# A change to a kernel

A Trainium2 kernel in raw Bass. Each change is traced through the code before it is run; then its result is given, and at the end why.

## The inputs

From the reference program:

~~~python
D_MODEL = 1024
BATCH = 1
SEQ = 256
DEPTH = 1
D_RNN = 1024
RNN_BLOCKS = 16
RNN_BW = D_RNN // RNN_BLOCKS
CONV_W = 4
LRU_C = 8.0
N_HEADS = 16
N_KV = 4
HEAD_DIM = 64
GROUP = N_HEADS // N_KV
WINDOW = 128
BLOCK_Q = 128
Q_DIM = N_HEADS * HEAD_DIM
KV_DIM = N_KV * HEAD_DIM
N_EXPERTS = 32
TOP_K = 4
D_FF = 1024
SWIGLU_LIMIT = 7.0
SWIGLU_ALPHA = 1.702
MOE_BLOCK = 128
EPS = 1e-6
SPLITS = (D_RNN, D_RNN, Q_DIM, KV_DIM, KV_DIM, D_MODEL, D_MODEL)
D_IN = sum(SPLITS)
DEPTH_2 = 2
N_MIXERS = 2
N_CONV_LAYERS = (DEPTH_2 + 1) // 2
N_ATTN_LAYERS = DEPTH_2 // 2
D_FF_2 = 2816
CONV_WIDTH = 3
N_HEADS_2 = D_MODEL // HEAD_DIM
DILATION_GROUPS = ((128, 1), (512, 4), (2048, 16))
N_GROUPS = len(DILATION_GROUPS)
BLOCK = 128
N_BUCKETS = 32
MAX_EXACT = N_BUCKETS // 2
MAX_DISTANCE = 2048
RMS_EPS = 1e-6
NEG_INF = -1e30
_drawn_inputs = setup_inputs
def setup_inputs(seed=0):
    out = dict(first_inputs(seed))
    for name, value in second_inputs(seed + 1).items():
        if name != "x":
            out[name + "_2"] = value
    return out
def setup_inputs(seed=0):
    import zlib
    import numpy as np
    out = dict(_drawn_inputs(seed))
    spreads = {}
    factors = {'norm_post_ffn': 2.717,
     'rg_b_a': 8.0,
     'rg_b_x': 5.773,
     'moe_b1': 5.608,
     'moe_b2': 6.661,
     'attn_q_gain_2': 8.0,
     'attn_k_gain_2': 8.0,
     'norm_ffn2_2': 2.806,
     'rel_bias_2': 2.982}
    for name, (base, spread) in spreads.items():
        noise = np.random.default_rng([zlib.crc32(name.encode()), seed]).standard_normal(out[name].shape)
        drawn = base * np.exp(spread * noise) if base else spread * noise
        out[name] = __import__('jax').numpy.asarray(drawn.astype(out[name].dtype))
    for name, factor in factors.items():
        out[name] = (out[name] * factor).astype(out[name].dtype)
    return out
~~~

## The kernel

This version passes the check below. Parts that the changes do not touch are left out, as marked.

~~~python
import math
from contextlib import contextmanager
import numpy as np
import concourse.bass as bass
from concourse import mybir
P = 128
D = 1024
S = 256
DC = D // P
TT = S // P
KV = 4
HEADS = 16
HD = 64
NE = 32
# ... lines 15 to 18 left out
SLOTS = 64
# ... lines 20 to 29 left out
COL = {}
NPAR = 0
for _name, _n in PARAMS:
    COL[_name] = NPAR
# ... lines 34 to 40 left out
    before = np.triu(np.ones((P, P), f), 1)
# ... lines 42 to 59 left out
        self.eng, self.sem, self.n = eng, sem, 0
# ... lines 61 to 67 left out
    def link(self, ins):
        self.mark(ins)
        self.wait()
# ... lines 71 to 80 left out
        self.n, self.tile, self.k0, self.kc, self.first, self.last = n, tile, k0, kc, first, last
# ... lines 82 to 96 left out
def block_program(nc, A, out, phases="ABCD"):
    f32, f32r, i32, u32 = mybir.dt.float32, mybir.dt.float32r, mybir.dt.int32, mybir.dt.uint32
    ALU, ACT, AX = mybir.AluOpType, mybir.ActivationFunctionType, mybir.AxisListType
    ds = bass.ds
    top = nc.sbuf_usable_end
    KB = 1024
# ... lines 103 to 112 left out
    PRM = r0("PRM", [NPAR])
    SM = r0("SM", [3 * P])
    IDENT, BEFORE, SLOT = (SM[:, i * P:(i + 1) * P] for i in range(3))
    MEAN = r0("MEAN", [P])
    ONE = r0("ONE", [P])
    EPSC = r0("EPSC", [1])
    XT = r0("XT", [DC, S])
    ADA = r0("ADA", [48])
    ADV = r0("ADV", [4, DC])
    RS = r0("RS", [S])
    SD = r0("SD", [S])
    LAMV = r0("LAMV", [6, DC])
    SINK = r0("SINK", [2, HEADS])
    STAT = r0("STAT", [8, 2])
    QKG = r0("QKG", [6])
    RSC = r0("RSC", [2, TT])
    QB = r0("QB", [DC])
    raw0 = r0.o
# ... lines 131 to 133 left out
    body0 = r0.o
    WS = r0("WS", [2, 32 * P], f32r)
    spare0 = r0.o
    SQ = Region(spare0)("SQ", [4, S])
    SSUM = Region(spare0 + 4 * KB)("SSUM", [S])
    CWIDE = Region(spare0 + 6 * KB)("CWIDE", [DC, 32])
    r0.o += 16 * KB
    hn0 = r0.o
    HN = r0("HN", [2, DC, S], f32r)
    HNH, HNL = HN[:, 0], HN[:, 1]
    work0 = r0.o
    PS = nc.alloc_psum_tensor("PS", [P, 8 * 512], f32)
    bank = [PS[:, b * 512:(b + 1) * 512] for b in range(8)]
    bias_rows = nc.dram_tensor("bias_rows", [N_GROUPS, HEADS, 384], f32, kind="Internal").ap()
    made = {}
    def sem(name):
        if name not in made:
            made[name] = nc.alloc_semaphore(name)
        return made[name]
# ... lines 153 to 274 left out
    def products(pe, L, x2, feed=None, after=None, defer=(0, 0), between=None, inside=None):
        fed = set()
        def chunk_of(u, k):
# ... lines 278 to 289 left out
            half = both[:, 0:S]
# ... lines 291 to 295 left out
            else:
# ... lines 297 to 299 left out
                half = half.rearrange("p (s n) -> p s n", s=2)
# ... lines 301 to 333 left out
    def add_half(dve, L, t, dst, scale=1.0):
# ... lines 335 to 347 left out
    act_f, vec = nc.scalar.activation, nc.vector
    TS, TTN, STT = vec.tensor_scalar, vec.tensor_tensor, vec.scalar_tensor_tensor
# ... lines 350 to 353 left out
    class Feed:
# ... lines 355 to 362 left out
            act.wait_ge(sem("added_x"), self.base + c + 1)
# ... lines 364 to 367 left out
        def dve_chunk(self, dve, c):
            dve.wait_ge(sem("hn_hi"), DC * self.h + c + 1)
            STT(HNL[:, c, :], XT[:, c, :], self.gain(c), HNH[:, c, :].bitcast(f32), ALU.mult, ALU.subtract).then_inc(sem("hn_lo"), 1)
# ... lines 371 to 382 left out
        def pe_mean(self, pe, columns=False):
            pe.wait_ge(sem("sq_summed"), DC * self.f + DC)
            if columns:
                for tt in range(TT):
                    nc.tensor.matmul(bank[7][:, tt:tt + 1], SSUM[:, tt * P:(tt + 1) * P], MEAN[:, 0:1], start=True,
                                     stop=True).then_inc(sem("column_mean"), 1)
            else:
                nc.tensor.matmul(bank[6][:, 0:S], MEAN[:, :], SSUM[:, :], start=True, stop=True).then_inc(sem("mean_done"), 1)
        def act_root(self, act):
            act.wait_ge(sem("mean_done"), self.k + 1)
            act_f(SD[:, :], bank[6][:, 0:S], ACT.Sqrt, bias=EPSC[:, 0:1]).then_inc(sem("root_done"), 1)
# ... lines 394 to 401 left out
    def setup_sp(sp):
        sp.dma_start(PRM[:, :], A["params"]).then_inc(sem("prm_loaded"), 16)
# ... lines 404 to 410 stand in the diff
        nc.gpsimd.memset(ONE[:, :], 1.0).then_inc(sem("filled"), 1)
        nc.gpsimd.memset(EPSC[:, :], EPS).then_inc(sem("filled"), 1)
        nc.gpsimd.memset(CWIDE[:, :, :], 0.0).then_inc(sem("filled"), 1)
# ... lines 414 to 420 stand in the diff
    def mixer():
        ra = Region(work0)
        XC = ra("XC", [DC, S])
        PROJ = ra("PROJ", [44, S])
        T1 = ra("T1", [DC, S])
        T2 = ra("T2", [DC, S])
        tables_at = ra.o
        KD = ra("KD", [KV, S])
        VT = ra("VT", [TT, KV * HD])
# ... lines 430 to 444 left out
        YR = Region(work0)("YR", [2, DC, S], f32r)
        YRH, YRL = YR[:, 0], YR[:, 1]
# ... lines 447 to 450 left out
        T3, GR, Q, K_, V_ = PROJ[:, 0:8, :], PROJ[:, 8:16, :], 16, 24, 26
# ... lines 452 to 462 left out
        def pool(pool):
            pool.dma_start(RB[0:BUCKETS + 1, :], A["rel_bias_x"]).then_inc(sem("rb_loaded"), 16)
            pool.dma_start(OH[0:BUCKETS + 1, :, :], A["onehot"].rearrange("b (g j) -> b g j", g=N_GROUPS)).then_inc(sem("rb_loaded"), 16)
            pool.wait_ge(sem("ada_mm"), ADA_FIRST - 1)
            pool.dma_start(BDA[:, :, :], A["bd_a"]).then_inc(sem("bd_loaded"), 16)
            pool.dma_start(BDX[:, :, :], A["bd_x"]).then_inc(sem("bd_loaded"), 16)
# ... lines 469 to 471 left out
            pool.dma_start(DIST[:, :], A["alibi"][:, HEADS - 1, :]).then_inc(sem("alibi_loaded"), 16)
# ... lines 473 to 477 left out
        def act(act):
            def table_rows(g):
                act.wait_ge(sem("rows_mm"), g + 1)
                act_f(RT[0:HEADS, g, :], bank[6][0:HEADS, 0:384], ACT.Copy).then_inc(sem("rows_ready"), 1)
# ... lines 482 to 491 stand in the diff
            row_of_ada(0)
            row_of_ada(1)
            act.wait_ge(sem("ada_ready"), 2)
            for c in range(DC):
                act.wait_ge(sem("scaled"), c + 1)
                act_f(HNH[:, c, :], T1[:, c, :], ACT.Identity, bias=ADA[:, c:c + 1], scale=ADV[:, 0, c:c + 1]).then_inc(sem("hn_hi"), 1)
            def gates(c):
                act.wait_ge(sem("gates_mm"), c + 1)
                b = bank[6 + c % 2]
                act_f(T1[:, c, :], b[:, 0:S], ACT.Sigmoid, bias=col("rg_b_a", c))
# ... lines 502 to 508 stand in the diff
                act_f(T1[:, c, :], T1[:, c, :], ACT.Tanh, scale=LAMV[:, 4, c:c + 1]).then_inc(sem("half_tanh"), 1)
            def exp(u):
# ... lines 511 to 513 left out
                act_f(ES[b][:, 0:n], ES[b][:, 0:n], ACT.Exp, bias=STAT[:, 0, b:b + 1],
                      accum_out=STAT[:, 1, b:b + 1]).then_inc(sem("a_exp"), 1)
                act_f(STAT[:, 2, b:b + 1], SINK[:, 0, x:x + 1], ACT.Exp,
                      bias=STAT[:, 0, b:b + 1]).then_inc(sem("a_sink"), 1)
            def behind(s):
# ... lines 519 to 523 left out
                    gates(s - 3)
                if 11 <= s < 15:
# ... lines 526 to 548 stand in the diff
                    act.wait_ge(sem("o_T"), m + 1)
                    act_f(YAH[:, m, :], bank[5][:, 0:S], ACT.Copy).then_inc(sem("ya_hi"), 1)
# ... lines 551 to 559 left out
            def round_merged(t):
                act.wait_ge(sem("merged"), t + 1)
                act_f(MGH[:, t, :], T1[:, t, :], ACT.Copy).then_inc(sem("mg_hi"), 1)
# ... lines 563 to 581 left out
            def square_out(t):
                act.wait_ge(evacuated, wout.t0 + t + 1)
                act_f(T2[:, t, :], T1[:, t, :], ACT.Square).then_inc(sem("post_sq"), 1)
            run_layer(act, win, hi_tile, work_win, behind)
            run_layer(act, wor, hi_tile, work_wor, lambda t: behind(win.T + t))
# ... lines 587 to 601 stand in the diff
                    pe.wait_ge(sem("rows_ready"), g)
                nc.tensor.matmul(bank[6][0:HEADS, 0:384], RB[0:BUCKETS + 1, g * HEADS:(g + 1) * HEADS],
                                 OH[0:BUCKETS + 1, g, :], start=True, stop=True).then_inc(sem("rows_mm"), 1)
            def ada(j):
# ... lines 606 to 610 left out
                for k in range(2):
                    for g in range(4):
                        last = nc.tensor.matmul(ada_bank(r)[32 * g:32 * g + 32, 0:S], CWIDE[:, 2 * q + k, :],
                                                w[:, k, S * g:S * (g + 1)], start=q == 0 and k == 0,
                                                stop=q == 3 and k == 1, tile_position=(0, 32 * g))
# ... lines 616 to 622 stand in the diff
            def gates(c):
# ... lines 624 to 630 left out
                nc.tensor.matmul(b[:, 0:S], BDA[:, c, :], XC[:, c, :], start=True, stop=True)
# ... lines 632 to 645 stand in the diff
                h = slice(64 * (x % 2), 64 * (x % 2) + 64)
# ... lines 647 to 653 left out
            def turn_keys(u):
# ... lines 655 to 661 stand in the diff
                    last = nc.tensor.transpose(bank[6][:, kb * P:(kb + 1) * P], ES[b][:, kb * P:(kb + 1) * P], IDENT)
# ... lines 663 to 701 left out
                ada(j)
# ... lines 703 to 725 stand in the diff
            o.link(TTN(z2, z, z, ALU.mult))
            o.link(vec.memset(pz, 1.0 / 17))
            for k in (15, 13, 11, 9, 7, 5, 3, 1):
                o.link(TTN(pz, pz, z2, ALU.mult))
                o.link(TS(pz, pz, 1.0 / k, None, ALU.add))
            o.link(STT(pz, pz, 2.0, z, ALU.mult, ALU.mult))
# ... lines 732 to 744 stand in the diff
                turned = ada_bank(r)[:, S:2 * S].rearrange("p (h g x) -> p g h x", h=2, g=4)[:, :, :, 0]
                ins = TTN(ADA[:, r * DC:(r + 1) * DC].rearrange("p (g h) -> p g h", g=4), turned,
                          PRM[:, COL["b_ada"] + r * DC:COL["b_ada"] + (r + 1) * DC].rearrange("p (g h) -> p g h", g=4), ALU.add)
# ... lines 748 to 757 left out
            vec.memset(STAT[:, 5, :], 0.0).then_inc(sem("ada_ready"), 1)
            for c in range(DC):
                o.link(TS(T2[:, c, :], T1[:, c, :], ADV[:, 0, c:c + 1], ADA[:, c:c + 1], ALU.mult, ALU.add))
                dve.wait_ge(sem("hn_hi"), c + 1)
                TTN(HNL[:, c, :], T2[:, c, :], HNH[:, c, :].bitcast(f32), ALU.subtract).then_inc(sem("hn_lo"), 1)
            def conv(c):
# ... lines 764 to 768 left out
                STT(y[:, 3:S], x[:, 0:S - 3], col("conv_w", c), y[:, 3:S], ALU.mult, ALU.add).then_inc(sem("conv_done"), 1)
            def peak(u):
# ... lines 771 to 783 left out
                TTN(m, m, SINK[:, 1, x:x + 1], ALU.min).then_inc(sem("a_max"), 1)
# ... lines 785 to 794 left out
            def out(u):
# ... lines 796 to 798 left out
                TS(OT[:, b, x * HD:(x + 1) * HD], bank[7][:, 0:HD], STAT[:, 4, b:b + 1], None, ALU.mult).then_inc(sem("a_out"), 1)
            def behind(s):
                if 1 <= s < 1 + DC:
                    conv(s - 1)
                if s == 12:
                    dve.wait_ge(sem("gates_out"), DC)
                    o.link(TTN(T2[:, :, :], T2[:, :, :], XC[:, :, :], ALU.mult))
                if s == 17:
                    dve.wait_ge(sem("rnn_act"), 1)
                    o.link(STT(T1[:, :, :], T3, 1.0, T1[:, :, :], ALU.add, ALU.mult))
# ... lines 809 to 817 stand in the diff
                    take_weights(s - FIRST - 1)
                if 0 <= s - FIRST - 2 < NU:
# ... lines 820 to 831 stand in the diff
                    if r != 3:
                        gain, plus = {2: ("norm_post_mix", 0.0), 4: ("norm_pre_ffn", 1.0), 5: ("norm_post_ffn", 0.0)}[r]
# ... lines 834 to 840 stand in the diff
                    TTN(YAL[:, m, :], bank[5][:, 0:S], YAH[:, m, :].bitcast(f32), ALU.subtract).then_inc(sem("ya_lo"), 1)
            def gate_rnn(t):
                g = PROJ[:, 28 + t, :]
                TTN(g, g, WT[:, t % 4, :], ALU.mult).then_inc(sem("wor_gated"), 1)
# ... lines 845 to 855 left out
            def lower_merged(t):
                dve.wait_ge(sem("mg_hi"), t + 1)
                TTN(MGL[:, t, :], T1[:, t, :], MGH[:, t, :].bitcast(f32), ALU.subtract).then_inc(sem("mg_lo"), 1)
            def work_woa(t):
# ... lines 860 to 866 left out
                TTN(T1[:, t, :], T1[:, t, :], PROJ[:, 28 + t, :], ALU.add).then_inc(sem("merged"), 1)
# ... lines 868 to 877 left out
            run_layer(dve, wor, lo_tile, work_wor, lambda t: behind(win.T + t), lambda t: ahead(win.T + t))
# ... lines 879 to 885 stand in the diff
                STT(XT[:, c, :], T1[:, c, :], ADV[:, 1, c:c + 1], XT[:, c, :], ALU.mult, ALU.add).then_inc(sem("x_ready"), 1)
# ... lines 887 to 893 stand in the diff
    UNROLLED = 4
    rw = Region(work0 + 32 * KB)
# ... lines 896 to 898 left out
    ACC = rw("ACC", [TT, D])
# ... lines 900 to 910 left out
    YE = rw("YE", [512])
    NBI = rw("NBI", [3 * NE], i32)
# ... lines 913 to 932 left out
    GSC = rs("GSC", [8])
    MSK = rs("MSK", [TT, NE])
    ONEH = rs("ONEH", [TT, NE])
    NBF = rs("NBF", [6, NE])
# ... lines 937 to 941 left out
    class Blocks:
# ... lines 943 to 945 left out
        def now(self):
            return self.eng.snap(self.reg, min_val=1, max_val=S // SLOTS * NE)
# ... lines 948 to 953 left out
    def expert_loads(sp):
        w1 = A["moe_w1"][0].rearrange("e (q p k) n -> e q p k n", q=4, p=P)
        w2 = A["moe_w2"][0].rearrange("e (q j p k) n -> e q p j (k n)", q=2, j=2, p=P)
        def load(e, g, i):
            w, q = (w1, i) if i < 4 else (w2, i - 4)
            src = w[e, q] if isinstance(e, int) else w[ds(e, 1), q].rearrange("a p k n -> (a p) k n")
            p = ring_place(g, i)[0]
            sp.dma_start(RING[p][:, :].rearrange("p (k n) -> p k n", k=2), src).then_inc(piece_loaded[p], 16)
# ... lines 962 to 986 stand in the diff
            if start < 2:
                f2 = second(e)
            for i in range(start, PIECES):
                if i < 2:
                    sp.wait_ge(sem("mm2_done"), f2 + i)
                else:
                    sp.wait_ge(sem("mm1_done"), f1 + (i - 2))
# ... lines 994 to 1000 left out
        sp.wait_ge(sem("mm2_done"), second(NE) + 1)
# ... lines 1002 to 1006 left out
    def experts():
        f = Feed.count
# ... lines 1009 to 1019 stand in the diff
                n = DC * f + c
# ... lines 1021 to 1027 left out
            nc.gpsimd.memset(ACC[:, :, :], 0.0).then_inc(sem("acc_ready"), 1)
        def act(act):
            for c in range(DC):
                n = DC * f + c
                act.wait_ge(sem("x_ready"), c + 1)
                act_f(H2F[:, c, :], XT[:, c, :], ACT.Copy, scale=ADV[:, 2, c:c + 1]).then_inc(sem("kept"), 1)
                if c >= 4:
                    act.wait_ge(sem("sq_summed"), n - 3)
                act_f(SQR[:, c % 4, :], XT[:, c, :], ACT.Square).then_inc(sem("sq_ready"), 1)
            act.wait_ge(sem("route_pe"), 2)
            act_f(RSC[:, 0, :], bank[7][:, 2 * NE:2 * NE + TT], ACT.Sqrt, bias=EPSC[:, 0:1]).then_inc(sem("h_root"), 1)
            for tt in range(TT):
# ... lines 1040 to 1042 left out
                act_f(EXL[:, tt, :], LG[:, tt, :], ACT.Exp, bias=GSC[:, tt:tt + 1]).then_inc(sem("top_exp"), 1)
            for m in range(4):
                act.wait_ge(sem("route_pe"), m + 3)
                act_f(H2K[:, m // 2, 512 * (m % 2):512 * (m % 2 + 1)].rearrange("p (q k x) -> p q x k", q=2, k=2),
                      bank[m][:, :].rearrange("p (q x k) -> p q x k", q=2, k=2), ACT.Copy,
                      scale=RSC[:, 1, m // 2:m // 2 + 1]).then_inc(sem("h_ready"), 1)
            act.wait_ge(sem("route_pe"), 9)
            act_f(PGT[:, :], bank[7][:, 0:S], ACT.Copy).then_inc(sem("pgt_ready"), 1)
# ... lines 1051 to 1060 stand in the diff
                              scale=1.702).then_inc(sem("sig_ready"), 1)
                    act.wait_ge(sem("comb_mm"), d * 4)
                    act.wait_ge(sem("pgt_mm"), d)
                    act_f(PGT[:, :], bank[6][:, 0:S], ACT.Copy).then_inc(sem("pgt_ready"), 1)
                    for j in range(2):
# ... lines 1066 to 1082 stand in the diff
                for h in range(2):
                    nc.tensor.matmul(bank[7][64 * h:64 * h + 64, 256 + 4 * k:260 + 4 * k], IDENT[:, k:P:2], ADA[:, 24 + h:32:2],
# ... lines 1085 to 1115 left out
            for tt in range(TT):
                last = nc.tensor.transpose(bank[7][:, tt * P:(tt + 1) * P], GAT[:, tt, :], IDENT)
# ... lines 1118 to 1123 stand in the diff
                pe.wait_ge(sem("pgt_ready"), d)
                for m in range(4):
                    tt, g = m // 2, m % 2
                    nc.tensor.matmul(bank[COMB[m]][:, :], PGT[64 * g:64 * g + 64, tt * P:(tt + 1) * P],
                                     YE[64 * g:64 * g + 64, :], start=True, stop=True).then_inc(sem("comb_mm"), 1)
            pe.wait_ge(sem("blocks_ready"), 1)
            pe.wait_ge(sem("b1_split"), 3)
            def expert(fours, g):
                e = fours * UNROLLED + g
                pe.wait_ge(sem("e_taken"), e + 1)
                with pe.Fori(0, blocks.of(e)):
# ... lines 1135 to 1144 left out
                    for q in range(4):
# ... lines 1146 to 1155 left out
                        last.then_inc(sem("mm1_done"), 1)
# ... lines 1157 to 1165 left out
                    for q in range(2):
# ... lines 1167 to 1175 left out
                        last.then_inc(sem("mm2_done"), 1)
                    blocks.end()
            with pe.Fori(0, NE // UNROLLED) as fours:
                for g in range(UNROLLED):
                    expert(fours, g)
# ... lines 1181 to 1193 stand in the diff
            vec.tensor_copy(RROW[0:1, :], bank[7][0:1, 0:NE]).then_inc(sem("row_taken"), 1)
            o.mark(vec.memset(GAT[:, :, :], 0.0))
            o.mark(vec.memset(NBF[0:1, 2, :], 1.0))
            dve.wait_ge(sem("router_row"), 2)
            o.mark(vec.tensor_copy(SH2[:, :].rearrange("p (q k) -> p k q", k=2), bank[7][:, 256:264].rearrange("p (k q) -> p k q", k=2)))
            TTN(RCON[:, :], bank[7][:, NE:2 * NE], RTB[:, :], ALU.add).then_inc(sem("row_taken"), 1)
# ... lines 1200 to 1210 left out
            for tt in range(TT):
                TS(GSC[:, tt:tt + 1], TOPV[:, tt, 0:1], -1.0, None, ALU.mult).then_inc(sem("top_ready"), 1)
# ... lines 1213 to 1233 left out
            o.link(TS(NBF[0:1, 1, :], cnt, float(SLOTS), 1.0, ALU.is_gt, ALU.add))
            for b in range(2, S // SLOTS):
# ... lines 1236 to 1242 stand in the diff
                    o.mark(STT(GAT[:, tt, half * SLOTS:half * SLOTS + NE], EXL[:, tt, :], GSC[:, 4 + tt:5 + tt], MSK[:, tt, :],
                               ALU.mult, ALU.mult))
            dve.wait_ge(sem("route_pe"), 8)
            o.mark(TTN(RANK[:, :, :], bank[6][:, 0:TT * NE].rearrange("p (t e) -> p t e", t=TT), ONEH[:, :, :], ALU.add))
            o.wait()
# ... lines 1248 to 1254 stand in the diff
                o.mark(vec.memset(HALVES[h, h], 1.0))
            for r in range(4):
                h = slice(r * NE, (r + 1) * NE)
                o.mark(vec.tensor_copy(PICK[h, :], IDENT[h, h]))
            dve.wait_ge(sem("b1_split"), 1)
            for r in (1, 3):
                low = slice(r * NE, (r + 1) * NE)
                TTN(B1S[low, :], B1[low, :], B1S[low, :].bitcast(f32), ALU.subtract).then_inc(sem("b1_split"), 1)
            o.wait()
            blocks = Blocks(dve, "dve")
            def add_sums(d):
                for m in range(4):
                    tt, g = m // 2, m % 2
                    dve.wait_ge(sem("comb_mm"), d * 4 + (m - 3))
                    a = ACC[:, tt, 512 * g:512 * (g + 1)]
                    TTN(a, a, bank[COMB[m]][:, :], ALU.add).then_inc(sem("added"), 1)
                dve.wait_ge(sem("added"), d * 4)
            with dve.Fori(0, NE) as e:
                vec.tensor_copy(RKE[:, :], RANK[:, :, ds(e, 1)].rearrange("p t a -> p (t a)"))
                vec.tensor_copy(GTE[:, :], GAT[:, :, ds(e, 1)].rearrange("p t a -> p (t a)"))
                TS(EH[:, :], HALVES[:, :], PICK[:, ds(e, 1)], None, ALU.mult).then_inc(sem("e_taken"), 1)
                dve.wait_ge(sem("e_taken"), e + 1)
                with dve.Fori(0, blocks.of(e)):
# ... lines 1278 to 1285 left out
                    TTN(XG[:, :, :], bank[4][:, :].rearrange("p (k s) -> p k s", k=DC),
                        SH2[:, :].rearrange("p (k a) -> p k a", a=1).to_broadcast([P, DC, SLOTS]), ALU.add).then_inc(sem("xg_ready"), 1)
                    pairs = PS[:, 0:1024].rearrange("p (n a) -> p n a", a=2)
                    halves = [slice(j * S, (j + 1) * S) for j in range(2)]
                    def clamp(j):
                        TS(GLU[:, halves[j]], pairs[:, halves[j], 0], 7.0, None, ALU.min).then_inc(sem("clamped"), 1)
                        TS(LIN[:, halves[j]], pairs[:, halves[j], 1], -7.0, 7.0, ALU.max, ALU.min).then_inc(sem("clamped"), 1)
                    def lin_times_glu(j):
                        dve.wait_ge(sem("clamped"), d * 4 + (2 * j - 2))
                        STT(LIN[:, halves[j]], LIN[:, halves[j]], 1.0, GLU[:, halves[j]], ALU.add, ALU.mult).then_inc(sem("lin_glu"), 1)
                    def times_sigmoid(j):
# ... lines 1297 to 1299 left out
                        TTN(AC[:, 2 * j:2 * j + 2, :].rearrange("p a b -> p b a"), lin, sig, ALU.mult).then_inc(sem("ac_ready"), 1)
# ... lines 1301 to 1303 left out
                    dve.wait_ge(sem("mm1_done"), d * 4)
# ... lines 1305 to 1308 left out
                    add_sums(d)
                    dve.wait_ge(sem("rk_next"), d)
                    dve.wait_ge(sem("pgt_mm"), d)
# ... lines 1312 to 1331 stand in the diff
        def __init__(self, L, DX, then, scale=1.0, rooted=True):
            self.L, self.DX, self.then, self.scale, self.rooted, self.base = L, DX, then, scale, rooted, updates["chunks"]
# ... lines 1334 to 1346 left out
        def dve(self, dve):
            def work(t):
# ... lines 1349 to 1353 left out
                TTN(XT[:, t, :], XT[:, t, :], d, ALU.add).then_inc(sem("added_x"), 1)
# ... lines 1355 to 1357 left out
        def pe(self, pe, x2, feed=None):
            products(pe, self.L, x2, feed=feed)
    ffn_count = [0]
    OPENING = (3, 6)
    def ffn(tag, norm, make_then):
# ... lines 1363 to 1368 left out
        gate, up, down = (by_name[f"{x}{tag}"] for x in ("gate", "up", "down"))
        then = make_then()
        update = Update(down, DX, then, 0.5)
# ... lines 1372 to 1376 left out
        def act(act):
            def silu(t):
                act.wait_ge(sem("rooted"), turn * FC + t + 1)
                act_f(GATE[:, t, :], GATE[:, t, :], ACT.Silu).then_inc(sem("gated"), 1)
# ... lines 1381 to 1386 left out
            def round_mid(t):
                act.wait_ge(sem("mid_mult"), turn * FC + t + 1)
                act_f(MIH[:, t, :], GATE[:, t, :], ACT.Copy).then_inc(sem("mid_hi"), 1)
# ... lines 1390 to 1395 left out
            run_layer(act, gate, hi_tile, work_gate)
            run_layer(act, up, hi_tile, work_up)
# ... lines 1398 to 1404 stand in the diff
            def work_gate(t):
                add_half(dve, gate, t, GATE[:, t, :])
                own_sum(dve, gate, t)
                if t == 0:
                    norm.dve_root(dve)
                TTN(GATE[:, t, :], GATE[:, t, :], RS[:, :], ALU.mult).then_inc(sem("rooted"), 1)
            def lower_mid(t):
                dve.wait_ge(sem("mid_hi"), turn * FC + t + 1)
                TTN(MIL[:, t, :], GATE[:, t, :], MIH[:, t, :].bitcast(f32), ALU.subtract).then_inc(sem("mid_done"), 1)
            def work_up(t):
# ... lines 1415 to 1417 left out
                TTN(GATE[:, t, :], GATE[:, t, :], UP[:, t % 4, :], ALU.mult).then_inc(sem("mid_mult"), 1)
# ... lines 1419 to 1425 left out
    def conv_mixer(norm, make_then):
# ... lines 1427 to 1429 left out
        B = rg("CB", [DC, S])
# ... lines 1431 to 1438 left out
        update = Update(co, DX, then)
# ... lines 1440 to 1517 left out
    def attention_mixer(norm, make_then):
# ... lines 1519 to 1534 left out
        update = Update(ao, DX, then, rooted=False)
# ... lines 1536 to 1724 left out
        def dve(dve):
# ... lines 1726 to 1766 left out
            def scale(c, i):
# ... lines 1768 to 1820 left out
    def feed_of(j, base):
        _, _, gain, row = steps[j]
        return Feed(lambda c: col(gain, row * DC + c), base, columns=steps[j][0] is attention_mixer)
    def run_steps():
        first = feed_of(0, updates["chunks"] - DC)
        def act(act):
            for c in range(DC):
# ... lines 1828 to 1834 stand in the diff
            made_feeds = []
# ... lines 1836 to 1839 left out
            norm = made_feeds[0]
    if steps:
        run_steps()
    def store(sp):
        if steps:
            for h in range(4):
                sp.wait_ge(sem("added_x"), updates["chunks"] - DC + 2 * h + 2)
                sp.dma_start(out[:, 2 * h:2 * h + 2, :], XT[:, 2 * h:2 * h + 2, :]).then_inc(sem("stored"), 16)
            sp.wait_ge(sem("stored"), 64)
        else:
            sp.wait_ge(sem("x_ready"), updates["whole"])
            sp.dma_start(out, XT[:, :, :]).then_inc(sem("stored"), 16)
            sp.wait_ge(sem("stored"), 16)
    phase(sp=store)
    with nc.Block() as block:
        @block.sync
        def _(sp):
# ... lines 1857 to 1859 left out
        def _(pool):
# ... lines 1861 to 1863 left out
        def _(act):
# ... lines 1865 to 1868 left out
        def _(dve):
# ... lines 1870 to 1873 left out
        def _(pe):
# ... lines 1875 to 1878 left out
def lay_out(inputs):
# ... lines 1880 to 1893 left out
    o = {
# ... lines 1895 to 1897 left out
        "sinks": np.tile(a["attn_sinks"][0], (P, 1)),
# ... lines 1899 to 1925 left out
~~~

## The check

Each version is built for the chip and then run in the instruction-level simulator with its race detector on. The run must end, and the outputs must be finite and agree with the reference within bounds. A version can fail by a data race, a semaphore race, a deadlock, NaN or inf, wrong values, a read of memory that it has not written, or a refusal by the build. The simulator fills memory that was never written with NaN and refuses most reads of bytes that still belong to an earlier tile. The race detector takes semaphore waits and drains, with what follows from them, as order. Queue order serves between TensorE's matmuls and transposes, except in the row-tile case below; on another engine it does not order a compute instruction's write after an earlier compute instruction's read, whatever the distance. It also counts as data races, when nothing orders them, two engines on one PSUM bank and 32-partition quadrant, reads included; two matmuls from different row tiles of one tiling mode into one bank and quadrant; and two Pool instructions in which different Q7 cores both read or both write the same 16 partitions, the cores being counted from each operand's start partition. A wait on an engine's compute instruction covers its earlier compute instructions. Most reads of SBUF or PSUM bytes last written under another tensor's name are refused, padding included.

## Change 1, to the kernel above

~~~diff
--- before.py
+++ after.py
@@ -404,7 +404,7 @@
         sp.dma_start(XT[:, :, :], A["xT"]).then_inc(sem("x_loaded"), 16)
         load_stream(sp, 0, 4)
         sp.dma_start(SM[:, :], A["small"]).then_inc(sem("small_loaded"), 16)
-        sp.dma_start(SINK[:, 0, :], A["sinks"]).then_inc(sem("sinks_loaded"), 16)
+        sp.dma_start(SINK[:, 0, :], A["sinks"]).then_inc(sem("small_loaded"), 16)
         load_stream(sp, 4, place_of["unit", by_name["wout"].n0 + 2])
     def setup_pool(pool):
         nc.gpsimd.memset(MEAN[:, :], 1.0 / D).then_inc(sem("filled"), 1)
@@ -414,7 +414,7 @@
     def setup_act(act):
         act.wait_ge(sem("filled"), 4)
         act.wait_ge(sem("prm_loaded"), 16)
-        act_f(CWIDE[:, :, 0], PRM[:, COL["c"]:COL["c"] + DC], ACT.Silu).then_inc(sem("silu_c"), 1)
+        act_f(CWIDE[:, :, 0], PRM[:, COL["c"]:COL["c"] + DC], ACT.Silu).then_inc(sem("act_begun"), 1)
     phase(sp=setup_sp, pool=setup_pool, act=setup_act)
     phase(sp=lambda sp: expert_loads(sp))
     phase(sp=lambda sp: load_stream(sp, place_of["unit", by_name["gate1_0"].n0], len(stream)))
@@ -482,10 +482,10 @@
             def row_of_ada(r):
                 act.wait_ge(sem("ada_mm"), 4 * r + 4)
                 act_f(AROW[:, r % 2, :], ada_bank(r)[:, 0:S], ACT.Copy).then_inc(sem("ada_row"), 1)
-            act.wait_ge(sem("lam_abs"), 1)
-            act_f(LAMV[:, 1, :], LAMV[:, 1, :], ACT.Exp, scale=-1.0).then_inc(sem("lam_exp"), 1)
+            act.wait_ge(sem("lam_step"), 1)
+            act_f(LAMV[:, 1, :], LAMV[:, 1, :], ACT.Exp, scale=-1.0).then_inc(sem("lam_step"), 1)
             act.wait_ge(sem("x_loaded"), 16)
-            act_f(T1[:, :, :], XT[:, :, :], ACT.Square).then_inc(sem("squared"), 1)
+            act_f(T1[:, :, :], XT[:, :, :], ACT.Square).then_inc(sem("act_begun"), 1)
             act.wait_ge(sem("mean_done"), 1)
             act_f(SD[:, :], bank[6][:, 0:S], ACT.Sqrt, bias=EPSC[:, 0:1]).then_inc(sem("root_done"), 1)
             first_splits(act, win, hi_tile)
@@ -502,7 +502,7 @@
                 act_f(T2[:, c, :], b[:, S:2 * S], ACT.Sigmoid, bias=col("rg_b_x", c)).then_inc(sem("gates_out"), 1)
             def decay(c):
                 if c == 0:
-                    act.wait_ge(sem("lam_ready"), 1)
+                    act.wait_ge(sem("lam_step"), 3)
                     act.wait_ge(sem("gates_out"), DC)
                 act_f(T3[:, c, :], T1[:, c, :], ACT.Exp, scale=LAMV[:, 5, c:c + 1]).then_inc(sem("decayed"), 1)
                 act.wait_ge(sem("decayed"), c + 1)
@@ -526,23 +526,23 @@
                     for c in range(2 * (s - 11), 2 * (s - 10)):
                         decay(c)
                 if s == 13:
-                    act.wait_ge(sem("v_T"), 1)
+                    act.wait_ge(sem("v_turned"), 1)
                     act.wait_ge(sem("rows_stored"), 16)
-                    act_f(VT[:, :, :], bank[6][:, :].rearrange("p (t n) -> p t n", t=TT), ACT.Copy).then_inc(sem("v_ready"), 1)
+                    act_f(VT[:, :, :], bank[6][:, :].rearrange("p (t n) -> p t n", t=TT), ACT.Copy).then_inc(sem("v_turned"), 1)
                 if s == 15:
                     act.wait_ge(sem("half_tanh"), DC)
                     act_f(T1[:, :, :], T1[:, :, :], ACT.Sqrt).then_inc(sem("rnn_act"), 1)
                 if 0 <= s - FIRST < NU:
                     exp(s - FIRST)
                 if s == 29:
-                    act.wait_ge(sem("lru_in"), 1)
+                    act.wait_ge(sem("rnn_dve"), 1)
                     act.wait_ge(evacuated, win.t0 + 28)
                     act_f(T1[:, :, :], GR, ACT.Square, scale=math.sqrt(0.044715)).then_inc(sem("rnn_act"), 1)
                 if s == 30:
-                    act.wait_ge(sem("gelu_in"), 1)
+                    act.wait_ge(sem("rnn_dve"), 2)
                     act_f(T1[:, :, :], T1[:, :, :], ACT.Tanh, scale=math.sqrt(2.0 / math.pi)).then_inc(sem("rnn_act"), 1)
                 if s == 33:
-                    act.wait_ge(sem("y_rnn"), 1)
+                    act.wait_ge(sem("rnn_dve"), 3)
                     act_f(YRH[:, :, :], T1[:, :, :], ACT.Copy).then_inc(sem("rnn_act"), 1)
                 if s in O_AT:
                     m = O_AT[s]
@@ -587,15 +587,15 @@
             run_layer(act, woa, hi_tile, work_woa)
             run_layer(act, wout, hi_tile, work_wout)
             square_out(DC - 1)
-            act.wait_ge(sem("post_mean"), 1)
-            act_f(SD[:, :], bank[6][:, 0:S], ACT.Sqrt, bias=EPSC[:, 0:1]).then_inc(sem("post_root"), 1)
+            act.wait_ge(sem("post_norm"), 1)
+            act_f(SD[:, :], bank[6][:, 0:S], ACT.Sqrt, bias=EPSC[:, 0:1]).then_inc(sem("post_norm"), 1)
         def pe(pe):
             pe.wait_ge(sem("filled"), 4)
-            pe.wait_ge(sem("squared"), 1)
+            pe.wait_ge(sem("act_begun"), 2)
             for c in range(DC):
                 last = nc.tensor.matmul(bank[6][:, 0:S], MEAN[:, :], T1[:, c, :], start=c == 0, stop=c == DC - 1)
             last.then_inc(sem("mean_done"), 1)
-            pe.wait_ge(sem("silu_c"), 1)
+            pe.wait_ge(sem("act_begun"), 1)
             def table_rows(g):
                 pe.wait_ge(sem("rb_loaded"), 32)
                 if g:
@@ -616,7 +616,7 @@
                 last.then_inc(sem("ada_mm"), 1)
             def turn_ada(r):
                 pe.wait_ge(sem("ada_row"), r + 1)
-                pe.wait_ge(sem("small_loaded"), 16)
+                pe.wait_ge(sem("small_loaded"), 32)
                 for h in range(2):
                     last = nc.tensor.transpose(ada_bank(r)[:, S + h * P:S + (h + 1) * P], AROW[:, r % 2, h * P:(h + 1) * P], IDENT)
                 last.then_inc(sem("ada_turned"), 1)
@@ -632,14 +632,14 @@
                 nc.tensor.matmul(b[:, S:2 * S], BDX[:, c, :], XC[:, c, :], start=True, stop=True)\
                     .then_inc(sem("gates_mm"), 1)
             def turn_values():
-                pe.wait_ge(sem("small_loaded"), 16)
+                pe.wait_ge(sem("small_loaded"), 32)
                 pe.wait_ge(evacuated, win.t0 + V_AT + 2)
                 pe.wait_ge(sem("gates_out"), DC)
                 for tt in range(TT):
                     for m in range(2):
                         last = nc.tensor.transpose(bank[6][:, (2 * tt + m) * P:(2 * tt + m + 1) * P],
                                                    PROJ[:, V_ + m, tt * P:(tt + 1) * P], IDENT)
-                last.then_inc(sem("v_T"), 1)
+                last.then_inc(sem("v_turned"), 1)
             def scores(u):
                 x, b = u // 2, u % 2
                 n = (b + 1) * P
@@ -655,7 +655,7 @@
                 b = u % 2
                 pe.wait_ge(sem("a_exp"), u + 1)
                 if u == 0:
-                    pe.wait_ge(sem("v_ready"), 1)
+                    pe.wait_ge(sem("v_turned"), 2)
                 else:
                     pe.wait_ge(sem("a_ET"), u)
                 for kb in range(b + 1):
@@ -703,23 +703,23 @@
             turn_ada(0)
             turn_ada(1)
             products(pe, win, HN, feed=lambda pe, k: pe.wait_ge(sem("hn_lo"), k + 1), after=behind)
-            pe.wait_ge(sem("yr_lo"), 1)
+            pe.wait_ge(sem("rnn_dve"), 4)
             products(pe, wor, YR, after=lambda t: behind(win.T + t))
             products(pe, woa, YA, feed=lambda pe, k: pe.wait_ge(sem("ya_lo"), k + 1))
             products(pe, wout, MG, feed=lambda pe, k: pe.wait_ge(sem("mg_lo"), k + 1))
             for c in range(DC):
                 pe.wait_ge(sem("post_sq"), c + 1)
                 last = nc.tensor.matmul(bank[6][:, 0:S], MEAN[:, :], T2[:, c, :], start=c == 0, stop=c == DC - 1)
-            last.then_inc(sem("post_mean"), 1)
+            last.then_inc(sem("post_norm"), 1)
         def dve(dve):
             o = own["dve"]
             dve.wait_ge(sem("prm_loaded"), 16)
             lam = PRM[:, COL["rg_lambda"]:COL["rg_lambda"] + DC]
             neg, e, z, z2, pz, den = (LAMV[:, r, :] for r in range(6))
             o.link(TS(neg, lam, -1.0, None, ALU.mult))
-            TTN(e, neg, lam, ALU.max).then_inc(sem("lam_abs"), 1)
+            TTN(e, neg, lam, ALU.max).then_inc(sem("lam_step"), 1)
             o.mark(TS(QB[:, :], PRM[:, COL["b_in"] + Q:COL["b_in"] + Q + DC], HD ** -0.5, None, ALU.mult))
-            dve.wait_ge(sem("lam_exp"), 1)
+            dve.wait_ge(sem("lam_step"), 2)
             o.link(TS(den, e, 2.0, None, ALU.add))
             o.link(vec.reciprocal(z2, den))
             o.link(TTN(z, e, z2, ALU.mult))
@@ -732,13 +732,13 @@
             o.link(TS(neg, neg, 0.0, None, ALU.max))
             o.link(TTN(pz, pz, neg, ALU.add))
             o.link(TS(pz, pz, 4.0, None, ALU.mult))
-            TS(den, pz, -2.0, None, ALU.mult).then_inc(sem("lam_ready"), 1)
+            TS(den, pz, -2.0, None, ALU.mult).then_inc(sem("lam_step"), 1)
             dve.wait_ge(sem("root_done"), 1)
             o.link(vec.reciprocal(RS[:, :], SD[:, :]))
             for c in range(DC):
                 TTN(T1[:, c, :], XT[:, c, :], RS[:, :], ALU.mult).then_inc(sem("scaled"), 1)
             first_splits(dve, win, lo_tile)
-            dve.wait_ge(sem("sinks_loaded"), 16)
+            dve.wait_ge(sem("small_loaded"), 32)
             o.link(TS(SINK[:, 1, :], SINK[:, 0, :], -1.0, None, ALU.mult))
             def take_ada(r):
                 dve.wait_ge(sem("ada_turned"), r + 1)
@@ -809,9 +809,9 @@
                     o.mark(vec.memset(T1[:, :, 0:1], 1.0))
                 if s == 18:
                     o.wait()
-                    TTN(T2[:, :, :], T2[:, :, :], T1[:, :, :], ALU.mult).then_inc(sem("lru_in"), 1)
+                    TTN(T2[:, :, :], T2[:, :, :], T1[:, :, :], ALU.mult).then_inc(sem("rnn_dve"), 1)
                 if 19 <= s < 23:
-                    dve.wait_ge(sem("lru_in"), 1)
+                    dve.wait_ge(sem("rnn_dve"), 1)
                     for c in range(2 * (s - 19), 2 * (s - 18)):
                         o.mark(vec.tensor_tensor_scan(XC[:, c, :], T3[:, c, :], T2[:, c, :], 0.0, ALU.mult, ALU.add))
                 if 0 <= s - FIRST - 1 < NU:
@@ -820,12 +820,12 @@
                     out(s - FIRST - 2)
                 if s == 29:
                     dve.wait_ge(sem("rnn_act"), 2)
-                    STT(T1[:, :, :], T1[:, :, :], 1.0, GR, ALU.add, ALU.mult).then_inc(sem("gelu_in"), 1)
+                    STT(T1[:, :, :], T1[:, :, :], 1.0, GR, ALU.add, ALU.mult).then_inc(sem("rnn_dve"), 1)
                 if s == 31:
                     dve.wait_ge(sem("rnn_act"), 3)
                     o.link(STT(T1[:, :, :], T1[:, :, :], 1.0, GR, ALU.add, ALU.mult))
                 if s == 32:
-                    STT(T1[:, :, :], T1[:, :, :], 0.5, XC[:, :, :], ALU.mult, ALU.mult).then_inc(sem("y_rnn"), 1)
+                    STT(T1[:, :, :], T1[:, :, :], 0.5, XC[:, :, :], ALU.mult, ALU.mult).then_inc(sem("rnn_dve"), 1)
                 if s in (8, 16, 24, 32):
                     r = 1 + s // 8
                     take_ada(r)
@@ -834,7 +834,7 @@
                         modulate(max(1, r - 2), r, gain, plus).then_inc(sem("ada_ready"), 1)
                 if s == 34:
                     dve.wait_ge(sem("rnn_act"), 4)
-                    TTN(YRL[:, :, :], T1[:, :, :], YRH[:, :, :].bitcast(f32), ALU.subtract).then_inc(sem("yr_lo"), 1)
+                    TTN(YRL[:, :, :], T1[:, :, :], YRH[:, :, :].bitcast(f32), ALU.subtract).then_inc(sem("rnn_dve"), 1)
                 if s in O_AT:
                     m = O_AT[s]
                     dve.wait_ge(sem("ya_hi"), m + 1)
@@ -879,7 +879,7 @@
             run_layer(dve, woa, lo_tile, work_woa)
             run_layer(dve, wout, lo_tile, work_wout)
             dve.wait_ge(sem("ada_ready"), 5)
-            dve.wait_ge(sem("post_root"), 1)
+            dve.wait_ge(sem("post_norm"), 2)
             o.link(vec.reciprocal(RS[:, :], SD[:, :]))
             for c in range(DC):
                 o.link(TTN(T1[:, c, :], T1[:, c, :], RS[:, :], ALU.mult))
@@ -887,7 +887,7 @@
         phase(pool=pool, act=act, pe=pe, dve=dve)
         updates["whole"] += DC
     mixer()
-    RING_AT = [raw0, raw0 + 16 * KB, spare0, work0, work0 + 16 * KB, body0, body0 + 16 * KB, hn0]
+    RING_AT = [raw0, raw0 + 16 * KB, body0, body0 + 16 * KB, hn0, spare0, work0, work0 + 16 * KB]
     RING = [Region(at)(f"RING{p}", [4 * D]) for p, at in enumerate(RING_AT)]
     piece_loaded = [sem(f"piece_loaded{p}") for p in range(len(RING))]
     PIECES = 6
@@ -962,25 +962,25 @@
         def first(e):
             return sp.value_load(NBI[0:1, ds(e + (NE - 1), 1)], min_val=1, max_val=4 * S // SLOTS * NE)
         def second(e):
-            return sp.value_load(NBI[0:1, ds(e + (2 * NE - 2), 1)], min_val=1, max_val=2 * S // SLOTS * NE)
+            return sp.value_load(NBI[0:1, ds(e + (2 * NE - 2), 1)], min_val=1, max_val=2 * S // SLOTS * NE + 2)
         wor, woa, wout = (by_name[x] for x in ("wor", "woa", "wout"))
         sp.wait_ge(sem("a_biased"), 2 * HEADS)
         sp.wait_ge(sem("ada_taken"), 6)
-        load(0, 0, 2)
+        load(0, 0, 5)
         load_stream(sp, place_of["unit", wout.n0 + 2], place_of["unit", wout.n0 + wout.N - 2] + 1)
         sp.wait_ge(mm_done, wor.end[7])
-        load(0, 0, 3)
+        load(1, 1, 0)
         sp.wait_ge(mm_done, woa.end[7])
-        load(0, 0, 4)
+        load(1, 1, 1)
         sp.wait_ge(lo_done, wout.n0 + wout.N)
         load(0, 0, 0)
         load(0, 0, 1)
         sp.wait_ge(mm_done, wout.end[7])
         for r in range(4):
             sp.dma_start(B1[r * NE:(r + 1) * NE, :], A["moe_b1"][0][:, r // 2 * FF:(r // 2 + 1) * FF]).then_inc(sem("b1_loaded"), 16)
-        load(0, 0, 5)
-        load(1, 1, 0)
-        load(1, 1, 1)
+        load(0, 0, 2)
+        load(0, 0, 3)
+        load(0, 0, 4)
         sp.wait_ge(sem("blocks_ready"), 1)
         def rest(e, g, start=0):
             f1 = first(e)
@@ -1009,11 +1009,11 @@
         Feed.count += 1
         def pool(pool):
             pool.wait_ge(sem("ya_lo"), DC)
-            nc.gpsimd.memset(YE[:, :], 0.0).then_inc(sem("y_ready"), 1)
+            nc.gpsimd.memset(YE[:, :], 0.0).then_inc(sem("filled"), 1)
             pool.dma_start(RTW[:, :, :], A["router_w"]).then_inc(sem("router_loaded"), 16)
             pool.dma_start(RTB[:, :], A["router_b"]).then_inc(sem("router_loaded"), 16)
             pool.dma_start(IOE[:, :], A["expert_no"]).then_inc(sem("router_loaded"), 16)
-            pool.wait_ge(sem("y_ready"), 1)
+            pool.wait_ge(sem("filled"), 5)
             for g in range(2):
                 pool.dma_start(YE[64 * g:64 * g + NE, :], A["moe_b2"][0][:, 512 * g:512 * (g + 1)]).then_inc(sem("b2_loaded"), 16)
             for c in range(DC):
@@ -1051,10 +1051,14 @@
             act.wait_ge(sem("b1_loaded"), 64)
             act_f(B1S[:, :], B1[:, :], ACT.Copy).then_inc(sem("b1_split"), 1)
             blocks = Blocks(act, "act")
+            def rows_out(d):
+                act.wait_ge(sem("mm2_done"), d * 2)
+                act_f(YE[:, :], bank[6][:, :], ACT.Copy).then_inc(sem("y_ready"), 1)
             act.wait_ge(sem("blocks_ready"), 1)
             with act.Fori(0, NE) as e:
                 with act.Fori(0, blocks.of(e)):
                     d = blocks.now()
+                    rows_out(d)
                     for j in range(2):
                         act.wait_ge(sem("clamped"), d * 4 + (2 * j - 3))
                         act_f(SIG[:, j * S:(j + 1) * S], GLU[:, j * S:(j + 1) * S], ACT.Sigmoid,
@@ -1066,17 +1070,19 @@
                         act.wait_ge(sem("at_mm"), d * 2 + (j - 1))
                         act_f(AT[:, 2 * j:2 * j + 2, :], bank[TURNED[j]][:, 0:S].rearrange("p (k s) -> p k s", k=2),
                               ACT.Copy).then_inc(sem("at_ready"), 1)
-                    act.wait_ge(sem("mm2_done"), d * 2)
-                    act_f(YE[:, :], bank[6][:, :], ACT.Copy).then_inc(sem("y_ready"), 1)
                     blocks.end()
+            d = blocks.now()
             if "C" in phases:
+                act.wait_ge(sem("mm1_done"), d * 4 - 4)
                 first_splits(act, by_name["gate1_0"], hi_tile)
-            act.wait_ge(sem("acc_done"), 1)
+            act_f(GSC[:, 6:7], EPSC[:, 0:1], ACT.Sqrt)
+            rows_out(d)
             for tt in range(TT):
+                act.wait_ge(sem("added"), d * 4 + (2 * tt - 2))
                 act_f(H2F[:, 4 * tt:4 * tt + 4, :], ACC[:, tt, :].rearrange("p (a s) -> p a s", a=4), ACT.Square,
                       accum_out=STAT[:, 5, tt:tt + 1]).then_inc(sem("ff_sq"), 1)
             act.wait_ge(sem("ff_sq"), 2)
-            act_f(STAT[:, 6, :], STAT[:, 5, :], ACT.Sqrt, scale=1.0 / D, bias=EPSC[:, 0:1]).then_inc(sem("ff_root"), 1)
+            act_f(STAT[:, 6, :], STAT[:, 5, :], ACT.Sqrt, scale=1.0 / D, bias=EPSC[:, 0:1]).then_inc(sem("ff_sq"), 1)
         def pe(pe):
             pe.wait_ge(sem("router_loaded"), 48)
             for k in range(2):
@@ -1118,6 +1124,9 @@
             last.then_inc(sem("route_pe"), 1)
             pe.wait_ge(sem("h_ready"), 4)
             pe.wait_ge(sem("b2_loaded"), 32)
+            for half in range(2):
+                h = slice(half * S, (half + 1) * S)
+                nc.tensor.matmul(bank[6][:, h], IDENT, YE[:, h], start=True, stop=True).then_inc(sem("mm2_done"), 1)
             blocks = Blocks(pe, "pe")
             def combine(d):
                 pe.wait_ge(sem("y_ready"), d)
@@ -1181,13 +1190,15 @@
             d = blocks.now()
             pe.wait_ge(sem("p_ready"), d)
             combine(d)
-            pe.wait_ge(sem("ff_scaled"), 2)
-            for m in range(4):
-                for c in range(2):
-                    for tt in range(TT):
-                        last = nc.tensor.transpose(bank[m][:, c * S + tt * P:c * S + (tt + 1) * P],
-                                                   ACC[:, tt, (2 * m + c) * P:(2 * m + c + 1) * P], IDENT)
-                last.then_inc(sem("ff_T"), 1)
+            for _ in range(7):
+                nc.tensor.matmul(bank[5][:, 0:2 * P], MEAN[:, :], SM[:, 0:2 * P], start=True, stop=True)
+            for tt in range(TT):
+                pe.wait_ge(sem("ff_scaled"), tt + 1)
+                for c in range(DC):
+                    last = nc.tensor.transpose(bank[4 + c // 2][:, c % 2 * S + tt * P:c % 2 * S + (tt + 1) * P],
+                                               ACC[:, tt, c * P:(c + 1) * P], IDENT)
+                    if tt == TT - 1:
+                        last.then_inc(sem("ff_T"), 1)
         def dve(dve):
             o = own["dve"]
             dve.wait_ge(sem("router_row"), 1)
@@ -1236,7 +1247,7 @@
                 o.link(STT(NBF[0:1, 1, :], cnt, float(b * SLOTS), NBF[0:1, 1, :], ALU.is_gt, ALU.add))
             o.link(vec.tensor_tensor_scan(NBF[0:1, 5, :], NBF[0:1, 2, :], NBF[0:1, 1, :], 0.0, ALU.mult, ALU.add))
             o.mark(TS(NBF[0:1, 2, :], NBF[0:1, 5, :], 4.0, -3.0, ALU.mult, ALU.add))
-            o.link(TS(NBF[0:1, 3, :], NBF[0:1, 5, :], 2.0, -1.0, ALU.mult, ALU.add))
+            o.link(TS(NBF[0:1, 3, :], NBF[0:1, 5, :], 2.0, 1.0, ALU.mult, ALU.add))
             vec.tensor_copy(NBI[0:1, :], NBF[0:1, 1:4, :].rearrange("p a e -> p (a e)")).then_inc(sem("blocks_ready"), 1)
             for half in range(2):
                 for tt in range(TT):
@@ -1248,7 +1259,7 @@
             vec.memset(STAT[:, 6, :], 0.0).then_inc(sem("gat_ready"), 1)
             dve.wait_ge(sem("blocks_ready"), 1)
             dve.wait_ge(sem("acc_ready"), 1)
-            dve.wait_ge(sem("small_loaded"), 16)
+            dve.wait_ge(sem("small_loaded"), 32)
             o.link(vec.memset(HALVES[:, :], 0.0))
             for half in range(2):
                 h = slice(half * SLOTS, (half + 1) * SLOTS)
@@ -1312,20 +1323,19 @@
                     blocks.end()
             d = blocks.now()
             vec.memset(STAT[:, 5, :], 0.0).then_inc(sem("p_ready"), 1)
-            add_sums(d)
-            vec.memset(STAT[:, 5, :], 0.0).then_inc(sem("acc_done"), 1)
             if "C" in phases:
                 first_splits(dve, by_name["gate1_0"], lo_tile)
-            dve.wait_ge(sem("ff_root"), 1)
+            add_sums(d)
+            dve.wait_ge(sem("ff_sq"), 3)
             o.link(vec.reciprocal(STAT[:, 7, :], STAT[:, 6, :]))
             for tt in range(TT):
                 TS(ACC[:, tt, :], ACC[:, tt, :], STAT[:, 7, tt:tt + 1], None, ALU.mult).then_inc(sem("ff_scaled"), 1)
-            for c in range(DC):
-                dve.wait_ge(sem("ff_T"), c // 2 + 1)
-                STT(XT[:, c, :], bank[c // 2][:, (c % 2) * S:(c % 2 + 1) * S], ADV[:, 3, c:c + 1], XT[:, c, :],
-                    ALU.mult, ALU.add).then_inc(sem("added_x"), 1)
         phase(pool=pool, act=act, pe=pe, dve=dve)
         updates["chunks"] += DC
+    def add_experts(dve, c):
+        dve.wait_ge(sem("ff_T"), c // 2 * 2 + 2)
+        STT(XT[:, c, :], bank[4 + c // 2][:, (c % 2) * S:(c % 2 + 1) * S], ADV[:, 3, c:c + 1], XT[:, c, :],
+            ALU.mult, ALU.add).then_inc(sem("added_x"), 1)
     if "B" in phases:
         experts()
     class Update:
@@ -1398,7 +1408,8 @@
             round_mid(FC - 1)
             update.act(act)
         def pe(pe):
-            products(pe, gate, HN, feed=norm.wait_chunk, after=lambda t: norm.pe_mean(pe) if t == 0 else None, defer=OPENING)
+            products(pe, gate, HN, feed=norm.wait_chunk, after=lambda t: norm.pe_mean(pe) if t == 0 else None,
+                     defer=(3, 0) if tag == "1_0" else OPENING)
             products(pe, up, HN)
             update.pe(pe, MI, feed=lambda pe, k: pe.wait_ge(sem("mid_done"), turn * FC + k + 1))
         def dve(dve):
@@ -1828,7 +1839,11 @@
                 first.act_chunk(act, c)
         def dve(dve):
             for c in range(DC):
-                first.dve_chunk(dve, c)
+                if "B" in phases:
+                    add_experts(dve, c)
+                if c:
+                    first.dve_chunk(dve, c - 1)
+            first.dve_chunk(dve, DC - 1)
         phase(pool=first.pool, act=act, dve=dve)
         norm = first
         for j, (step, args, _, _) in enumerate(steps):
~~~

### Trace

1. Hunks in order.
 - Setup: `sinks_loaded` merges into `small_loaded` (waits become 32); `silu_c` and `squared` merge into `act_begun`.
 - Mixer: `lam_*` become `lam_step`; `v_T`/`v_ready` become `v_turned`; `lru_in`, `gelu_in`, `y_rnn`, `yr_lo` become `rnn_dve`; `post_mean`/`post_root` become `post_norm`.
 - `RING_AT` is permuted and the early `load` calls are renumbered. `second` gains 2, in NBF row 3 and in max_val.
 - The YE memset signals `filled`. PE adds two identity matmuls YE to bank 6. ACT moves the YE copy to block start (`rows_out`).
 - Tail: ACT splits gate1_0 earlier, a Sqrt writes GSC column 6, and Square waits `added`. PE adds seven matmuls into bank 5, and the transposes move to banks 4-7. DVE splits before `add_sums`; `acc_done` goes. The XT update moves to `add_experts`, and `defer` becomes (3, 0) for tag 1_0.

2. `act_begun`: both increments are on ACT, Silu then Square. PE waits 2 and later 1, so no wait can be met by the wrong increment. `small_loaded`: two DMAs add 16 each; every printed wait is 32, the only count at which both have landed. The Trainium skill's DMA page warns about partial counts when DMAs share a semaphore; waiting for the full total avoids that.

3. `lam_step`: DVE 1, ACT waits 1 and makes 2, DVE waits 2 and makes 3, ACT `decay` waits 3. Each increment follows a wait on the previous one. `v_turned`: PE 1, ACT waits 1 and makes 2, PE waits 2. `rnn_dve`: s=18 gives 1, s=29 gives 2, s=32 gives 3, s=34 gives 4, all on DVE; readers use 1, 2, 3, 4 in that meaning. `post_norm`: PE 1, ACT 2, DVE waits 2.

4. Do the ring loads land in free bytes? With six pieces and eight places, expert 0 uses p0-p5 and expert 1 starts at p6, p7. Now p5=spare0, p6=work0, p7=work0+16K. `load(0, 0, 5)` comes after `ada_taken`, as the old spare0 load did; `load(1, 1, 0)` after `wor.end[7]` goes to work0, as before; `load(1, 1, 1)` after `woa.end[7]` goes to work0+16K; pieces 2, 3, 4 go to body0, body0+16K, hn0 after `wout.end[7]`. The address and wait pairs are unchanged.

5. `mm2_done` base. The identity matmuls give 2, so block d ends at 2d+2. Piece 0 of expert e reuses piece 4 of expert e-2 (6e-8). Row 3 is now 2*cum+1; `f2 + 0` = 2*cum+1 is the first mm2 half of that expert's last block, and `f2 + 1` the second. The final wait `second(NE) + 1` = 2*cum(30)+2 means all of expert 30. Each count rises by exactly two. The largest value, 2*128+1=257, is under the new maximum 258.

6. YE chain. `rows_out(1)` waits `mm2_done` 2 and copies bank 6 over YE, giving `y_ready` 1; `combine(1)` waits 1. At middle block d, `rows_out(d)` waits 2d, which is block d-1's mm2, and makes `y_ready` d. At the end d=T+1: it waits 2T+2, makes T+1, and `combine(T+1)` matches. The first identity reads YE after `b2_loaded` 32, and the whole tile is memset, so no unwritten byte enters. `filled`: four setup memsets plus this one make 5.

7. Does the identity write into bank 6 race with DVE's `RANK` read of bank 6? That read is marked and `o.wait()`ed before `gat_ready`; the GAT transposes need that signal (their wait is left out), and the identity follows them on PE.

8. Tail on ACT. WS is body0 to body0+32K, now places p2, p3. Expert 31 starts at 186, which is 2 mod 8, so p2, p3 hold its w1 pieces 0 and 1. `act.wait_ge(sem("mm1_done"), d * 4 - 4)` is 4T, all mm1 reads. Expert 29's w2 pieces also used p2, p3, but were earlier. DVE waited `mm1_done` 4T in the last block. The raw loads start after expert 30, and expert 31 uses only p2-p7, so raw0 is free.

9. Could the new order deadlock? ACT: hi splits, `rows_out`, then Squares. DVE: `p_ready`, lo splits (need hi), `add_sums`. PE: `combine` needs `p_ready` T+1 and `y_ready` T+1. ACT reaches `rows_out` without needing DVE's adds, so no cycle appears; the insides of `first_splits` are left out.

10. Square for tt=0 waits `added` 4d-2: sums m=0,1 done; tt=1 waits 4d. STAT row 5's memset precedes the adds on DVE, so `added` covers it; its removed twin was a second zeroing. `ff_sq` 2 gates the root, which makes 3; DVE waits 3 before reading STAT row 6 and before scaling ACC, which covers both Squares. GSC columns 0, 1, 4, 5 are visible in use; column 6 is written here and not read in printed lines.

11. Dummy matmuls: `nc.tensor.matmul(bank[5][:, 0:2 * P], MEAN[:, :], SM[:, 0:2 * P], ...)` follow the final `combine(d)` with no wait. Is bank 5 still being read? Banks 0, 1 (pairs), 4 (XG) and 6 (YE) are not it. If bank 5 is in `TURNED`, ACT's AT copies preceded the last mm2 and are finished. If it were in `COMB`, DVE's `add_sums` would collide. `COMB` is defined in left-out lines, so this stays unsettled and yields no finding.

12. Transposes into banks 4-7 wait `ff_scaled` tt+1, which follows `ff_sq` 3, which follows ACT's final bank 6 read and all DVE adds. `ff_T` rises once per c in the tt=1 pass; `add_experts` waits c//2*2+2: 2 for c=0,1, 6 for c=4,5, 8 for c=6,7. Both chunks of a bank are finished before DVE reads it, so PE and DVE do not share a bank in the transposes.

13. Next phase. DVE runs `add_experts(c)`, then `dve_chunk(c-1)`, whose `hn_hi` wait depends on `added_x`, so XT is written before it is read. ACT's `act_chunk` waits base+c+1, and c=0 needs only the first add. No engine waits on a later DVE step. `pe_mean` overwrites bank 6 after `sq_summed` `DC * self.f + DC`, which needs all eight adds, so the c=4,5 reads have ended. Gate products may start while DVE still reads banks 5-7; their banks and the meaning of `defer` are in left-out lines. Moving the transposes off banks 0-3 and shortening `defer` are consistent with products confined to low banks.

14. Weighing: the semaphore merges, the ring permutation and the +2 shift all balance. The riskiest new access that the printed lines settle is the WS split during expert 31, closed by `mm1_done` at `d * 4 - 4`. The remaining exposure is a bank race through `COMB` or the deferred products, which no printed line shows. The forecast is a pass.

Verdict before the run: it passes the check (chance of passing: 77 in 100).

### Result

The version passed the check. It also gave the right result on a Trainium2 chip.

## Why change 1 passed

A near version failed with a data race:

~~~text
PsumBankConflict: PSUM bank conflict (core 0): DVE READ(PS) and the earlier PE WRITE(PS) both use PSUM bank 0, partitions 0-31, and nothing orders them: the earlier instruction is PE instruction #3984 and engine DVE is only synchronized with PE instructions through #3983.
Prior Instruction I-12025 :  PE Matmult out=[dt.float32@PS_set+384:[[4096, 128], [1, 128]]] in=[dt.float32@SM_50_set:[[384, 128], [1, 128]], dt.float32@ACC_107_set+1152:[[2048, 128], [1, 128]]] start_tensor_calc=True stop_tensor_calc=True is_transpose=True tile_size=(128, 128) tile_position=(0, 0)  update:S[ff_T]++1
[cut]
~~~

From that version to this one:

~~~diff
--- before.py
+++ after.py
@@ -1196,5 +1196,5 @@
                 pe.wait_ge(sem("ff_scaled"), tt + 1)
                 for c in range(DC):
-                    last = nc.tensor.transpose(bank[c // 2][:, c % 2 * S + tt * P:c % 2 * S + (tt + 1) * P],
+                    last = nc.tensor.transpose(bank[4 + c // 2][:, c % 2 * S + tt * P:c % 2 * S + (tt + 1) * P],
                                                ACC[:, tt, c * P:(c + 1) * P], IDENT)
                     if tt == TT - 1:
@@ -1334,6 +1334,6 @@
         updates["chunks"] += DC
     def add_experts(dve, c):
-        dve.wait_ge(sem("ff_T"), c + 1)
-        STT(XT[:, c, :], bank[c // 2][:, (c % 2) * S:(c % 2 + 1) * S], ADV[:, 3, c:c + 1], XT[:, c, :],
+        dve.wait_ge(sem("ff_T"), c // 2 * 2 + 2)
+        STT(XT[:, c, :], bank[4 + c // 2][:, (c % 2) * S:(c % 2 + 1) * S], ADV[:, 3, c:c + 1], XT[:, c, :],
             ALU.mult, ALU.add).then_inc(sem("added_x"), 1)
     if "B" in phases:
~~~

The place that the near version broke is the hand-over from the expert tail's transposes to the XT update. `ff_T` rises once for each `c` in the pass with `tt == TT - 1`, and one PSUM bank holds two chunks, `c` and its neighbour. `dve.wait_ge(sem("ff_T"), c // 2 * 2 + 2)` therefore waits for 2, 4, 6 or 8, so both chunks of a bank are written before DVE reads either.

The near version waited for `c + 1`. For `c = 0` that is 1, reached by the first chunk's transpose. The blamed PE instruction #3984 writes `PS_set+384` and reads `ACC_107_set+1152`: 384 = 256 + 128 and 1152 = 1024 + 128, so it is `c = 1`, `tt = 1`, in bank 0. DVE was synchronised only through #3983. The unnamed DVE read is likely the `STT` for `c = 0`.

The deciding rule comes from the check and the message, and the Trainium skill's PSUM page agrees: two engines must not use one bank and quadrant unordered, even at different columns. The move from `bank[c // 2]` to `bank[4 + c // 2]` does not by itself order this pair, which would still share a bank under `c + 1` (not run). No message tests what the move is for.

The trace in hindsight. Step 12 decided it: it counted `ff_T` once per `c` and found that the waits 2, 6 and 8 (and 4 for c=2,3) finish both chunks of a bank before DVE reads it. Step 14 ranks the WS split as the riskiest settled access; the near run shows the `ff_T` count was a place that really broke. Step 11 left bank 5 open because `COMB` is unprinted, and step 13 left the deferred gate products open; step 9 left out the inside of `first_splits`, and step 7 an unprinted wait. The pass settles that the simulator found no race or deadlock there; it does not show which unprinted line gives the order.

To carry over. When a PE-to-DVE hand-over through PSUM is split into finer semaphore counts, check that each wait covers every PE write to the bank and quadrant being read that nothing else orders against the read, not just the columns being read.
